# A change to a kernel

A Trainium2 kernel in raw Bass for eight cores. Each change is traced through the code before it is run; then its result is given, and at the end why.

## The inputs

From the reference program:

~~~python
D_MODEL = 1024
BATCH = 8
SEQ = 8192
DEPTH = 1
EPS = 1e-6
D_FF = 2816
A_WIDTH = 1024
A_GROUPS = 8
A_GROUP_DIM = A_WIDTH // A_GROUPS
A_CHUNK = 128
B_HEADS = 4
B_KEY_DIM = D_MODEL // 2
B_VAL_DIM = D_MODEL
B_HEAD_K = B_KEY_DIM // B_HEADS
B_HEAD_V = B_VAL_DIM // B_HEADS
B_GATE_RANK = 16
B_GATE_TAU = 16.0
B_CHUNK = 64
IN_SIZES = (A_WIDTH, A_WIDTH,
            B_KEY_DIM, B_KEY_DIM,
            B_VAL_DIM, B_VAL_DIM,
            B_GATE_RANK,
            2 * D_MODEL)
D_IN = sum(IN_SIZES)
kernel_name = "hybrid_gmlp_gla_macaron_block"
def setup_inputs(seed: int = 0) -> dict:
    key = jax.random.key(seed)
    ks = iter(jax.random.split(key, 32))
    L = DEPTH
    def w(shape, fan_in):
        return jax.random.normal(next(ks), shape, jnp.float32) * fan_in ** -0.5
    def gain(shape):
        return 1.0 + 0.1 * jax.random.normal(next(ks), shape, jnp.float32)
    def small(shape, scale):
        return scale * jax.random.normal(next(ks), shape, jnp.float32)
    return {
        "x": jax.random.normal(next(ks), (BATCH, SEQ, D_MODEL), jnp.float32),
        "ffn1_norm": gain((L, D_MODEL)),
        "ffn1_w_in": w((L, D_MODEL, 2 * D_FF), D_MODEL),
        "ffn1_w_out": w((L, D_FF, D_MODEL), D_FF),
        "mix_norm": gain((L, D_MODEL)),
        "w_in": w((L, D_MODEL, D_IN), D_MODEL),
        "b_gate": small((L, 2 * D_MODEL), 0.1),
        "a_ln_gain": gain((L, A_WIDTH)),
        "a_ln_bias": small((L, A_WIDTH), 0.02),
        "a_w_s": w((L, A_GROUPS, A_CHUNK, A_CHUNK), A_CHUNK),
        "a_b_s": gain((L, A_GROUPS, A_CHUNK)),
        "b_w_alpha": w((L, B_GATE_RANK, B_KEY_DIM), B_GATE_RANK),
        "b_b_alpha": small((L, B_KEY_DIM), 0.5),
        "b_head_norm": gain((L, B_HEADS, B_HEAD_V)),
        "w_proj_a": w((L, A_WIDTH, D_MODEL), A_WIDTH),
        "w_proj_b": w((L, B_VAL_DIM, D_MODEL), B_VAL_DIM),
        "w_o": w((L, D_MODEL, D_MODEL), D_MODEL),
        "ffn2_norm": gain((L, D_MODEL)),
        "ffn2_w_in": w((L, D_MODEL, 2 * D_FF), D_MODEL),
        "ffn2_w_out": w((L, D_FF, D_MODEL), D_FF),
        "final_norm": gain((D_MODEL,)),
    }
~~~

## The kernel

This version passes the check below. Parts that the changes do not touch are left out, as marked.

~~~python
import numpy as np
from contextlib import ExitStack
import concourse.bass as bass
import concourse.mybir as mybir
from concourse.bass_utils import run_bass_kernel_spmd
F32 = mybir.dt.float32
BF16 = mybir.dt.bfloat16
AF = mybir.ActivationFunctionType
ALU = mybir.AluOpType
AX = mybir.AxisListType
D = 1024
DFF = 2816
NF = DFF // 128
T = 512
SEQ = 8192
EPS = 1e-6
QSCALE = 128 ** -0.5
NRING = 4
PAD = 128
C_U, C_VA, C_Q, C_K, C_VB, C_R, C_ALR, C_G = 0, 1024, 2048, 2560, 3072, 4096, 5120, 5136
MW_NAMES = ["k", "q", "vb0", "vb1", "va0", "va1", "r0", "r1", "u0", "u1",
            "g0", "p0", "g1", "p1", "g2", "p2", "g3", "p3", "wo0", "wo1"]
# ... lines 23 to 38 stand in the diff
    "t_attn": ("sc_mm", "kv_mm", "o_mm", "kt_mm", "ss_mm"),
    "t_gate": ("g_mm", "pa_mm", "pb_mm"),
}
SEMAPHORE = {name: group for group, names in SHARED.items() for name in names}
class Signals:
    def __init__(self, nc, es, known):
        self.nc, self.es, self.known = nc, es, known
        self.sems, self.count, self.found = {}, {}, {}
    def sem(self, name):
        if name not in self.sems:
            self.sems[name] = self.es.enter_context(self.nc.semaphore(name))
            self.count[name] = 0
        return self.sems[name]
    def up(self, name, *key):
        group = SEMAPHORE.get(name, name)
        s = self.sem(group)
        self.count[group] += 1
        self.found[(name,) + key] = (group, self.count[group])
        return s, 1
    def dma(self, name, *key):
        s = self.sem(name)
        self.count[name] += 16
        self.found[(name,) + key] = (name, self.count[name])
        return s, 16
    def same(self, new, old):
        self.found[new] = self.found[old]
    def at(self, name, *key):
        if self.known is None:
            return self.sem("counting"), 1
        name, value = self.known[(name,) + key]
        return self.sem(name), value
    def put(self, key, what):
        self.found[key] = what
    def get(self, *key):
        return 0 if self.known is None else self.known[key]
def write_program(nc, es, S, n_pass):
    LAST = n_pass - 1
    def dram_in(name, shape):
        return nc.dram_tensor(name, list(shape), F32, kind="ExternalInput").ap()
    x_d = dram_in("x", (n_pass, 4, 128, 2 * T))
# ... lines 79 to 82 left out
        "f2i": dram_in("w_f2i", (11, 128, 4096)),
        "f2o": dram_in("w_f2o", (8, 128, NF * 128)),
    }
    wf_d = dram_in("w_first", (2, 8, 128, 512))
    walr_d = dram_in("walr", (128, 256))
    cols_d = dram_in("cols", (128, 96))
    wst_d = dram_in("wst", (128, 1024))
    bs_d = dram_in("bs_bc", (128, 1024))
    wal_d = dram_in("wal4", (128, 512))
    umask_d = dram_in("umask", (128, 128))
    y_d = nc.dram_tensor("y", [n_pass, 4, 128, 2 * T], F32, kind="ExternalOutput").ap()
    w_scr = {k: nc.dram_tensor("s_" + k, [v.shape[0], 128, v.shape[2] + PAD], BF16, kind="Internal").ap()
             for k, v in w_src.items()}
    def sb(name, shape, dt):
        return es.enter_context(nc.sbuf_tensor("sb_" + name, list(shape), dt))
    X = [sb(f"x{i}", (128, 8, T), F32) for i in range(3)]
    H = [sb(f"h{i}", (128, 8, T), BF16) for i in range(2)]
    Bt = sb("Bt", (128, NF, T), BF16)
    uT = sb("uT", (128, 8, T), BF16)
    mt = sb("mt", (128, 8, T), BF16)
    vbm = sb("vbm", (128, 8, 512), BF16)
    ogT = sb("ogT", (128, 8, T), BF16)
    kptm = sb("kptm", (128, 4, 4, 128), BF16)
    EE = sb("EE", (128, 8192), BF16)
    ring = sb("ring", (128, NRING, 4096), BF16)
    ta = sb("ta", (128, 4, T), F32)
    tq = sb("tq", (128, 2, T), F32)
    acc = sb("acc", (128, T), F32)
    rstd = sb("rstd", (128, T), F32)
    tabA = sb("tabA", (128, 8, 128), F32)
    Tst = sb("Tst", (128, 4, 256), F32)
    WsTm = sb("WsTm", (128, 8, 128), BF16)
    wal4 = sb("wal4", (128, 512), BF16)
    walr = sb("walr", (128, 8, 32), BF16)
    alr = sb("alr", (128, T), BF16)
    mask1 = sb("mask1", (128, 128), BF16)
    ones_b = sb("ones_b", (128, 128), BF16)
    ident = sb("ident", (128, 128), BF16)
    smask = sb("smask", (128, T), BF16)
# ... lines 122 to 129 stand in the diff
    eps_c = cols[:, 60:61]
    one_c = cols[:, 61:62]
    bgh = small[:, 0:16]
    negh = small[:, 16:32]
    dcol = small[:, 32:48]
    nba = small[:, 48:52]
    def bn6(s):
# ... lines 137 to 144 stand in the diff
        return Gf[:, s * 1024 + half * 512:s * 1024 + half * 512 + 512]
    def G2(s):
        return Gf[:, s * 1024:s * 1024 + 1024]
    def E1(h):
        return EEf[:, 1024 * h:1024 * h + 512]
    def E2(h):
        return EEf[:, 1024 * h + 512:1024 * h + 1024]
    def Sbf(s):
        return EE[:, 1024 * s:1024 * s + 1024]
    def scm(s):
        return EE[:, 4096 + 512 * s:4096 + 512 * s + 512]
    def Gt(t):
        return Gf[:, 512 * t:512 * t + 512]
    def rh(h):
        return EEf[:, 2048 + 512 * h:2048 + 512 * h + 512]
    def sp_t(m):
        return EEf[:, 512 * (m % 4):512 * (m % 4) + 512]
# ... lines 162 to 167 left out
    Td = {"uT": uT[:], "mt": mt[:], "vbm": vbm[:],
          "ogT": ogT[:],
          "kptm": kptm[:].rearrange("p h s n -> p h (s n)"),
          "EE": EE[:].rearrange("p (c n) -> p c n", c=16)}
    hid = {0: [Bt[:, c, :] for c in range(NF)],
           1: [Td[n][:, c, :] for n, k in (("uT", 8), ("mt", 8), ("vbm", 6)) for c in range(k)],
           2: [Td["vbm"][:, 6, :], Td["vbm"][:, 7, :]] + [Td["ogT"][:, c, :] for c in range(8)] +
# ... lines 175 to 180 left out
    wst = EEf[:, 0:1024]
    wm = EEf[:, 1024:2048]
# ... lines 183 to 201 left out
    def tensor_program(e):
        held = [None] * 8
        turn = [0]
        def bank(mm, key, freed):
            b = turn[0] % 8
            turn[0] += 1
            if held[b]:
                e.wait_ge(*S.at(*held[b]))
            held[b] = freed
            S.put(("bank", mm) + key, b)
            return b
# ... lines 213 to 267 left out
        def ws_sums(part):
            for half in range(2):
                if part == 0:
                    wsb.append(bank("ws_sum", (half,), ("tabA",)))
                e.wait_ge(*S.at("ws_part", part))
# ... lines 273 to 294 left out
        def k_transposed(p, s):
            b = bank("kt_mm", (p, s), ("kt", p, s))
            e.wait_ge(*S.at("k_dec", p, 3))
            if p == 0:
                e.wait_ge(*S.at("ident"))
            for h in range(4):
                ins = e.transpose(ps[b][:].bitcast(BF16)[:, 128 * h:128 * h + 128], kp(h)[:, tok(s)], ident[:])
# ... lines 302 to 320 left out
        def attn_out(p, t):
            h, vh = divmod(t, 2)
            o = (h % 2) * 256 + vh * 128
            b = bank("o_mm", (p, t), ("og", p, t))
            for s in range(4):
                if t == 0:
                    e.wait_ge(*S.at("scm", p, s))
                    e.wait_ge(*S.at("sbf", p, s, 3))
                e.matmul(ps[b][:, tok(s)], vbm[:, 2 * s + h // 2, o:o + 128], scm(s)[:, col(h)], start=True, stop=False)
                ins = e.matmul(ps[b][:, tok(s)], Sbf(s)[:, 128 * t:128 * t + 128], qo(h)[:, tok(s)], start=False,
# ... lines 331 to 337 stand in the diff
                    ins = e.matmul(ps[b][32 * h:32 * h + 32, :], ones_b[:, 0:32], ogT[:, 2 * h + vh, :],
                                   start=vh == 0, stop=vh == 1, tile_position=(0, 32 * h))
            ins.then_inc(*S.up("ss_mm", p))
        def mixer(p, hi):
            uk, uq = (p, "mw", MW["k"]), (p, "mw", MW["q"])
            W = weights(uk)
            for h in range(4):
                b = bank("k_mm", (p, h), ("k_dec", p, h))
                for kc in range(8):
                    if h == 0:
# ... lines 348 to 362 left out
            k_transposed(p, 2)
            kv(p, 0)
            scores(p, 2)
            k_transposed(p, 3)
            tok_pair(p, hi, 2, ("vb0", "vb1"), "vb_mm", "vb")
            kv(p, 1)
            scores(p, 3)
            tok_pair(p, hi, 3, ("vb0", "vb1"), "vb_mm", "vb")
            kv(p, 2)
            tok_pair(p, hi, 0, ("va0", "va1"), "va_mm", "va")
# ... lines 373 to 386 stand in the diff
                b = bank("sp_mm", (p, m), ("sp", p, m))
                e.wait_ge(*S.at("ln", p, 3))
                for s in range(4):
                    ins = e.matmul(ps[b][:, tok(s)], uT[:, m, tok(s)], WsTm[:, m, :])
                ins.then_inc(*S.up("sp_mm", p, m))
                b = bank("u_mm", (p, m), ("u_gelu", p, m))
                rows(ps[b][:], W, col(m % 4), lambda kc: H[hi][:, kc, :]).then_inc(*S.up("u_mm", p, m))
                unit_done(u, "u_mm", p, m)
            for m in range(8):
                j, jj = divmod(m, 2)
# ... lines 397 to 410 left out
                for kc in range(8):
                    if m == 0 and kc in (0, 6, 7):
                        e.wait_ge(*S.at("og_t", p, {0: 5, 6: 6, 7: 7}[kc]))
                    ins = e.matmul(ps[b][:], W[:, kc, col(2 + jj)], ogT[:, kc, :], start=kc == 0, stop=kc == 7)
# ... lines 415 to 456 left out
        def ffn_out(f, blk, tag, kind, dec=None):
# ... lines 458 to 461 left out
        e.wait_ge(*S.at("zero"))
# ... lines 463 to 530 left out
    def scalar_program(e):
        table = [None]
        turn = [0]
        def tables(*names):
            if table[0] not in names:
                table[0] = names[0]
                e.preload_act_table_set(TAB_SET[names[0]])
# ... lines 538 to 560 left out
        def silu_a(blk, c):
            tables("silu")
            i = S.get("tp", blk, c)
            e.wait_ge(*S.at("in_scaled", blk, c))
            e.activation(out=ta[:, i, :], in_=ta[:, i, :], func=AF.Silu).then_inc(*S.up("in_silu", blk, c))
        def decay_head(blk, h):
            t = temp("dec", (blk, h), ("scan", blk, h))
            tables("exp")
            e.wait_ge(*S.at("dec_mm", blk, h))
            e.activation(out=t, in_=ps[S.get("bank", "dec_mm", blk, h)][:], func=AF.Exp, scale=-1.0,
                         bias=nba[:, h:h + 1]).then_inc(*S.up("dec_exp", blk, h))
            e.wait_ge(*S.at("dec_exp", blk, h))
            e.activation(out=t, in_=t, func=AF.Ln, bias=one_c).then_inc(*S.up("dec_ln", blk, h))
        def decay_exp(blk, h):
            tables("exp")
            e.wait_ge(*S.at("scan", blk, h))
            e.activation(out=E1(h), in_=E2(h), func=AF.Exp, scale=-1.0 / 16.0).then_inc(*S.up("e1", blk, h))
            e.wait_ge(*S.at("e1", blk, h))
            e.activation(out=E2(h), in_=E2(h), func=AF.Exp, scale=1.0 / 16.0).then_inc(*S.up("e2", blk, h))
        def vb(p, s, half):
            e.wait_ge(*S.at("vb_mm", p, s, half))
            e.copy(out=vbm[:, 2 * s + half, :], in_=ps[S.get("bank", "vb_mm", p, s, half)][:]).then_inc(
                *S.up("vb", p, s, half))
        def k_copy(p, s):
            e.wait_ge(*S.at("kt_mm", p, s))
            e.copy(out=kptm[:, :, s, :], in_=ps[S.get("bank", "kt_mm", p, s)][:].bitcast(BF16)[:, 0:512].rearrange(
                "p (h n) -> p h n", h=4)).then_inc(*S.up("kt", p, s))
        def state(p, s):
            for h in range(4):
                e.wait_ge(*S.at("t_new", p, s, h))
                e.activation(out=Sbf(s + 1)[:, 256 * h:256 * h + 256], in_=Tst[:, h, :], func=AF.Copy,
                             scale=dcol[:, 4 * h + s:4 * h + s + 1]).then_inc(*S.up("sbf", p, s + 1, h))
        def va(p, s, half):
            tables("gelu")
            e.wait_ge(*S.at("va_mm", p, s, half))
            e.activation(out=Gv(s, half), in_=ps[S.get("bank", "va_mm", p, s, half)][:], func=AF.Gelu).then_inc(
                *S.up("va", p, s, half))
        def o_square(p, t):
# ... lines 599 to 604 stand in the diff
            e.wait_ge(*S.at("r_mm", p, t))
            e.activation(out=tile, in_=ps[S.get("bank", "r_mm", p, t)][:], func=AF.Tanh, scale=0.5).then_inc(
                *S.up("r_tanh", p, t))
        def u_gelu(p, m):
            t = temp("u", (p, m), ("u", p, m))
            tables("gelu")
            e.wait_ge(*S.at("u_mm", p, m))
            e.activation(out=t, in_=ps[S.get("bank", "u_mm", p, m)][:], func=AF.Gelu).then_inc(*S.up("u_gelu", p, m))
        def g_tanh(p, m, br):
            t = temp("g", (p, m, br), ("merged", p, m))
            tables("gelu", "silu")
            e.wait_ge(*S.at("g_mm", p, m, br))
            e.activation(out=t, in_=ps[S.get("bank", "g_mm", p, m, br)][:], func=AF.Tanh,
                         bias=bgh[:, 8 * br + m:8 * br + m + 1], scale=0.5).then_inc(*S.up("g_tanh", p, m, br))
        def silu(f, blk, c):
            t = temp("f", (f, blk, c), ("gated", f, blk, c))
            tables("silu")
            e.wait_ge(*S.at("fa_mm", f, blk, c))
            e.activation(out=t, in_=ps[S.get("bank", "fa_mm", f, blk, c)][:], func=AF.Silu).then_inc(
                *S.up("silu", f, blk, c))
        def norm_squares(kind, blk):
            for c in range(8):
# ... lines 627 to 635 left out
                yield
# ... lines 637 to 642 left out
        tables("exp")
        e.wait_ge(*S.at("sum0", 7))
        e.activation(out=rstd[:], in_=ps[S.get("bank", "sum0")][:], func=AF.Ln, bias=eps_c, scale=1.0 / D).then_inc(
            *S.up("ln0"))
        e.wait_ge(*S.at("ln0"))
        e.activation(out=rstd[:], in_=rstd[:], func=AF.Exp, scale=-0.5).then_inc(*S.up("rstd0"))
# ... lines 649 to 672 left out
        for p in range(n_pass):
            early, last = p < 2, p == LAST
            fill = norm_squares("MX", 1) if p == 0 else norm_squares("F2", 0) if p == 1 else iter(())
            for _ in fill:
# ... lines 677 to 679 left out
            else:
                e.wait_ge(*S.at("t_zero"))
# ... lines 682 to 688 left out
            vb(p, 1, 1)
            k_copy(p, 2)
            k_copy(p, 3)
            state(p, 0)
            vb(p, 2, 0)
            vb(p, 2, 1)
            state(p, 1)
            vb(p, 3, 0)
            vb(p, 3, 1)
            state(p, 2)
# ... lines 699 to 707 stand in the diff
                u_gelu(p, m)
            for m in range(8):
                g_tanh(p, m, 0)
                g_tanh(p, m, 1)
                next(fill, None)
                next(fill, None)
                if p == 0 and m >= 5:
                    decay_head(1, m - 5)
                    decay_exp(1, m - 5)
            if p == 0:
# ... lines 718 to 720 left out
            if p == 1:
                silu("F2", 0, 0)
                for c in range(1, NF):
                    silu("F2", 0, c)
                    if c == 1:
                        fill = norm_squares("MX", 2)
                    next(fill, None)
                    next(fill, None)
                nxt = 2
            elif not last:
                fill = norm_squares("F2", p - 1)
                for c in range(NF):
                    silu("F1", p + 1, c)
                    if c > 0:
                        next(fill, None)
                        next(fill, None)
# ... lines 737 to 741 left out
            else:
                fill = norm_squares("F2", p)
                silu("F2", p - 1, 0)
                for c in range(1, NF):
                    silu("F2", p - 1, c)
                    next(fill, None)
                    next(fill, None)
# ... lines 749 to 753 left out
            fill = norm_squares("FIN", p - 1)
            next(fill)
            for h in range(4):
                decay_head(nxt, h)
                decay_exp(nxt, h)
                next(fill)
            for _ in fill:
# ... lines 761 to 764 left out
        for half in range(2):
# ... lines 766 to 770 left out
            tables("exp")
            e.wait_ge(*S.at("end_sum", half))
            e.activation(out=rstd[:, tk], in_=ps[S.get("bank", "end_sum", half)][:, 0:256], func=AF.Ln, bias=eps_c,
                         scale=1.0 / D).then_inc(*S.up("end_ln", half))
            e.wait_ge(*S.at("end_ln", half))
            e.activation(out=rstd[:, tk], in_=rstd[:, tk], func=AF.Exp, scale=-0.5).then_inc(*S.up("end_rstd", half))
    def vector_program(e):
        fill = [iter(())]
        norms = [0]
        tp = [0]
        def step(n=1):
            for _ in range(n):
                next(fill[0], None)
        def flush():
            for _ in fill[0]:
                pass
        def sq_add(kind, blk, c):
# ... lines 788 to 790 left out
            e.tensor_tensor(out=acc[:], in0=acc[:], in1=tq[:, c % 2, :], op=ALU.add).then_inc(
                *S.up("sq_add", kind, blk, c))
        def sums_to_pool(kind, blk, t):
# ... lines 794 to 799 left out
            e.tensor_reduce(out=R[:, 0:16], in_=t.rearrange("p (t n) -> p t n", t=16), axis=AX.X,
                            op=ALU.add).then_inc(*S.up("rs_part", n))
# ... lines 802 to 806 left out
            e.tensor_reduce(out=rq[0:32, 64:80], in_=R[0:32, :].rearrange("p (q t) -> p t q", q=4), axis=AX.X,
                            op=ALU.add).then_inc(*S.up("rs_sum", kind, blk))
        def scale_from_pool(kind, blk, t):
            e.wait_ge(*S.at("rs_pow", kind, blk))
# ... lines 811 to 814 left out
            e.transpose(out=t.rearrange("p (t n) -> p t n", t=16),
                        in_=rq[:, 64:80].unsqueeze(2).to_broadcast([128, 16, 32])).then_inc(*S.up("rstd", kind, blk))
        def norm(kind, blk, hi=None):
            x = X[buf(blk)]
            for c in range(1, 8):
                sq_add(kind, blk, c)
                yield
            sums_to_pool(kind, blk, rstd[:])
            yield
            yield
            yield
            scale_from_pool(kind, blk, rstd[:])
            yield
            e.wait_ge(*S.at("rstd", kind, blk))
            for c in range(8):
                dst = x[:, c, :] if hi is None else H[hi][:, c, :]
                e.scalar_tensor_tensor(out=dst, in0=x[:, c, :], scalar=cols[:, CN[kind] + c:CN[kind] + c + 1],
                                       in1=rstd[:], op0=ALU.mult, op1=ALU.mult).then_inc(*S.up("norm_h", kind, blk, c))
                if hi is not None or c % 2:
                    yield
        def raw_h(blk, c, arrived):
            e.wait_ge(*S.at(*arrived))
            e.tensor_scalar(out=Hx[blk][:, c, :], in0=X[blk][:, c, :], scalar1=cols[:, c:c + 1], scalar2=None,
                            op0=ALU.mult).then_inc(*S.up("raw_h", blk, c))
        def cast_piece(j, c):
            e.wait_ge(*S.at(f"wf{c}", j))
            e.tensor_copy(out=ring[:, j, 512 * c:512 * c + 512], in_=EEf[:, 512 * c:512 * c + 512]).then_inc(
                *S.up("w_cast", j, c))
        def in_scale(blk, c):
# ... lines 844 to 847 left out
            e.tensor_tensor(out=ta[:, i, :], in0=ps[S.get("bank", "in_a", blk, c)][:], in1=rs0[blk],
                            op=ALU.mult).then_inc(*S.up("in_scaled", blk, c))
        def in_gate(blk, c):
            e.wait_ge(*S.at("in_silu", blk, c))
            e.wait_ge(*S.at("in_b", blk, c))
            e.tensor_tensor(out=hid[blk][c], in0=ps[S.get("bank", "in_b", blk, c)][:],
                            in1=ta[:, S.get("tp", blk, c), :], op=ALU.mult).then_inc(*S.up("in_gated", blk, c))
        def row_a(m, blk):
# ... lines 856 to 858 left out
            e.tensor_tensor(out=ta[:, i, :], in0=ps[S.get("bank", "row_a", blk, m)][:], in1=rs0[blk],
                            op=ALU.mult).then_inc(*S.up("row_a_scaled", blk, m))
            e.wait_ge(*S.at("row_a_scaled", blk, m))
            e.scalar_tensor_tensor(out=X[blk][:, m, :], in0=ta[:, i, :], scalar=0.5, in1=X[blk][:, m, :],
                                   op0=ALU.mult, op1=ALU.add).then_inc(*S.up("row_a_out", blk, m))
        def alr_copy(blk):
            e.wait_ge(*S.at("alr_mm", blk))
            e.tensor_copy(out=alr[:], in_=ps[S.get("bank", "alr_mm", blk)][:]).then_inc(*S.up("alr", blk))
        def scan(blk, h):
            e.wait_ge(*S.at("dec_ln", blk, h))
            e.tensor_tensor_scan(out=E2(h), data0=smask[:], data1=ta[:, S.get("ta", "dec", blk, h), :], initial=0.0,
                                 op0=ALU.mult, op1=ALU.add).then_inc(*S.up("scan", blk, h))
# ... lines 871 to 874 left out
        def x_row(done, mm, mmkey, dst):
            e.wait_ge(*S.at(mm, *mmkey))
            e.scalar_tensor_tensor(out=dst, in0=ps[S.get("bank", mm, *mmkey)][:], scalar=0.5, in1=dst,
                                   op0=ALU.mult, op1=ALU.add).then_inc(*S.up(*done))
        def gated(f, blk, c):
            e.wait_ge(*S.at("silu", f, blk, c))
            e.wait_ge(*S.at("fb_mm", f, blk, c))
            e.tensor_tensor(out=Bt[:, c, :], in0=ps[S.get("bank", "fb_mm", f, blk, c)][:],
                            in1=ta[:, S.get("ta", "f", f, blk, c), :], op=ALU.mult).then_inc(
                                *S.up("gated", f, blk, c))
        def score_mask(p, s):
            e.wait_ge(*S.at("sc_mm", p, s))
            e.tensor_tensor(out=scm(s).rearrange("p (h n) -> p h n", h=4),
                            in0=ps[S.get("bank", "sc_mm", p, s)][:].rearrange("p (h n) -> p h n", h=4),
                            in1=mask1[:].unsqueeze(1).to_broadcast([128, 4, 128]), op=ALU.mult).then_inc(
                                *S.up("scm", p, s))
        def state(p, s):
            for h in range(4):
# ... lines 893 to 897 left out
                e.scalar_tensor_tensor(out=Tst[:, h, :], in0=Tst[:, h, :], scalar=sc,
                                       in1=ps[S.get("bank", "kv_mm", p, s, h // 2)][:, o:o + 256],
                                       op0=ALU.mult, op1=ALU.add).then_inc(*S.up("t_new", p, s, h))
# ... lines 901 to 907 left out
        def ln_apply(p, s):
            e.wait_ge(*S.at("ln_pow", p, s))
            e.tensor_scalar(out=uT[:, :, tok(s)], in0=G2(s).rearrange("p (g n) -> p g n", g=8),
                            scalar1=mv(s)[:, 0:1], scalar2=mv(s)[:, 1:2], op0=ALU.subtract,
                            op1=ALU.mult).then_inc(*S.up("ln", p, s))
        def r_gated(p, t):
            tile = ta[:, S.get("ta", "r", p, t), :]
            e.wait_ge(*S.at("r_tanh", p, t))
            e.scalar_tensor_tensor(out=tile, in0=tile, scalar=1.0, in1=ps[S.get("bank", "r_mm", p, t)][:], op0=ALU.add,
                                   op1=ALU.mult).then_inc(*S.up("r_gated", p, t))
            e.wait_ge(*S.at("r_gated", p, t))
            e.wait_ge(*S.at("o_sq", p, t))
# ... lines 920 to 947 stand in the diff
                                   in0=ps[S.get("bank", "sp_mm", p, m)][:].rearrange("p (s n) -> p s n", s=4),
                                   scalar=cols[:, CN_LG + m:CN_LG + m + 1],
                                   in1=tabA[:, m, :].unsqueeze(1).to_broadcast([128, 4, 128]),
                                   op0=ALU.mult, op1=ALU.add).then_inc(*S.up("sp", p, m))
        def u_gated(p, m):
            e.wait_ge(*S.at("u_gelu", p, m))
            e.wait_ge(*S.at("sp", p, m))
            e.tensor_tensor(out=uT[:, m, :], in0=ta[:, S.get("ta", "u", p, m), :], in1=sp_t(m),
                            op=ALU.mult).then_inc(*S.up("u", p, m))
        def branch(p, m, br):
            name, mm = ("pa", "pa_mm") if br == 0 else ("pb", "pb_mm")
            t = ta[:, S.get("ta", "g", p, m, br), :]
            e.wait_ge(*S.at("g_tanh", p, m, br))
            e.wait_ge(*S.at(mm, p, m))
            e.scalar_tensor_tensor(out=t, in0=t, scalar=1.0, in1=ps[S.get("bank", mm, p, m)][:], op0=ALU.add,
                                   op1=ALU.mult).then_inc(*S.up(name, p, m))
        def merge(p, m):
            e.wait_ge(*S.at("pa", p, m))
            e.wait_ge(*S.at("pb", p, m))
            e.tensor_tensor(out=mt[:, m, :], in0=ta[:, S.get("ta", "g", p, m, 0), :],
                            in1=ta[:, S.get("ta", "g", p, m, 1), :], op=ALU.add).then_inc(*S.up("merged", p, m))
        def mix_rows(p):
            for m in range(8):
                x_row(("x_mix", p, m), "wo_mm", (p, m), X[buf(p)][:, m, :])
                step()
        e.memset(ring[:, 3, 0:512], 0.0).then_inc(*S.up("zero"))
        e.memset(ones_b[:], 1.0)
        e.memset(negh, -0.5).then_inc(*S.up("negh"))
# ... lines 976 to 1014 left out
                in_gate(blk, c)
        def constants():
            e.memset(smask[:], 1.0).then_inc(*S.up("smask_1"))
            e.wait_ge(*S.at("smask_1"))
            e.memset(smask[:].rearrange("p (s n) -> p s n", s=4)[:, :, 0:1], 0.0)
            e.wait_ge(*S.at("c_walr"))
            e.tensor_copy(out=walr[:].rearrange("p k n -> p (k n)"), in_=walr_st)
            e.wait_ge(*S.at("c_wal"))
            e.tensor_copy(out=wal4[:], in_=wal_st)
            e.wait_ge(*S.at("c_umask"))
            e.tensor_copy(out=mask1[:], in_=u_st)
# ... lines 1026 to 1033 stand in the diff
            yield
            e.wait_ge(*S.at("c_wst"))
            e.tensor_tensor(out=wm.rearrange("p (g n) -> p g n", g=8), in0=wst.rearrange("p (g n) -> p g n", g=8),
                            in1=u_st.unsqueeze(1).to_broadcast([128, 8, 128]), op=ALU.mult).then_inc(*S.up("wm", 0))
            e.wait_ge(*S.at("wm", 0))
            e.tensor_copy(out=WsTm[:].rearrange("p g n -> p (g n)"), in_=wm)
            for part in range(3):
                if part:
                    e.wait_ge(*S.at("ws_sum", part - 1))
                    e.wait_ge(*S.at("wm", part))
                e.tensor_copy(out=hi_st, in_=wm).then_inc(*S.up("ws_part", part))
                if part < 2:
                    e.wait_ge(*S.at("ws_part", part))
                    e.tensor_tensor(out=wm, in0=wm, in1=hi_st, op=ALU.subtract).then_inc(*S.up("wm", part + 1))
                yield
            e.wait_ge(*S.at("ws_sum", 2))
            e.wait_ge(*S.at("c_bs"))
            for g in range(8):
                ins = e.scalar_tensor_tensor(
                    out=tabA[:, g, :], in0=ps[S.get("bank", "ws_sum", g // 4)][:, (g % 4) * 128:(g % 4) * 128 + 128],
                    scalar=cols[:, CN_LB + g:CN_LB + g + 1], in1=tabA[:, g, :], op0=ALU.mult, op1=ALU.add)
            ins.then_inc(*S.up("tabA"))
            yield
# ... lines 1057 to 1067 left out
        def rest(kind, blk, hi):
            x = X[buf(blk)]
            sums_to_pool(kind, blk, rstd[:])
            yield
            scale_from_pool(kind, blk, rstd[:])
            e.wait_ge(*S.at("rstd", kind, blk))
            yield
            for c in range(8):
                e.scalar_tensor_tensor(out=H[hi][:, c, :], in0=x[:, c, :],
                                       scalar=cols[:, CN[kind] + c:CN[kind] + c + 1], in1=rstd[:], op0=ALU.mult,
                                       op1=ALU.mult).then_inc(*S.up("norm_h", kind, blk, c))
            yield
        fill[0] = rest("MX", 0, 0)
        step()
        row_a(6, 1)
        step()
        step()
# ... lines 1085 to 1094 left out
        e.memset(Tst[:].rearrange("p h n -> p (h n)"), 0.0).then_inc(*S.up("t_zero"))
# ... lines 1096 to 1100 left out
        for p in range(n_pass):
            early, last = p < 2, p == LAST
            if p == 0:
                fill[0] = norm("MX", 1, 1)
            elif p == 1:
                fill[0] = norm("F2", 0, 1 - hp)
            for h in range(4):
                e.wait_ge(*S.at("k_mm", p, h))
                e.wait_ge(*S.at("e2", p, h))
                e.tensor_tensor(out=kp(h), in0=ps[S.get("bank", "k_mm", p, h)][:], in1=E2(h), op=ALU.mult).then_inc(
                    *S.up("k_dec", p, h))
                step()
            for h in range(4):
                e.wait_ge(*S.at("q_mm", p, h))
                e.scalar_tensor_tensor(out=qo(h), in0=ps[S.get("bank", "q_mm", p, h)][:], scalar=QSCALE, in1=E1(h),
                                       op0=ALU.mult, op1=ALU.mult).then_inc(*S.up("q_dec", p, h))
                step()
            step(2)
            score_mask(p, 0)
            score_mask(p, 1)
            step(2)
            state(p, 0)
            score_mask(p, 2)
            step(2)
            state(p, 1)
            score_mask(p, 3)
            step(2)
            state(p, 2)
            step()
            ln_stats(p, 0)
            state(p, 3)
            ln_apply(p, 0)
            for s in range(1, 4):
                step(2)
                ln_stats(p, s)
                ln_apply(p, s)
# ... lines 1137 to 1149 stand in the diff
                branch(p, m, 0)
                step(2)
                branch(p, m, 1)
                merge(p, m)
                step(1 if m > 3 else 0)
                if p == 0 and m == 3:
                    alr_copy(1)
                if p == 0 and m >= 5:
                    scan(1, m - 5)
                    chunk_decay(1, m - 5)
            flush()
# ... lines 1161 to 1166 left out
            if p == 1:
                gated("F2", 0, 0)
                mix_rows(1)
                fill[0] = norm("MX", 2, hp)
                for c in range(1, NF):
                    gated("F2", 0, c)
                    step(2)
                flush()
                prev, nxt, hn = 0, 2, hp
            elif not last:
                gated("F1", p + 1, 0)
                mix_rows(p)
                fill[0] = norm("F2", p - 1, hp)
                for c in range(1, NF):
                    gated("F1", p + 1, c)
                    step(2)
                flush()
                fill[0] = norm("MX", p + 1, 1 - hp)
                for m in range(8):
                    x_row(("x_ffn", "F1", p + 1, m), "row_mm", ("F1", p + 1, m), X[buf(p + 1)][:, m, :])
                    if m > 0:
                        step()
                for c in range(NF):
                    gated("F2", p - 1, c)
                    step(2)
                flush()
                prev, nxt = p - 1, p + 1
                hp = 1 - hp
            else:
                gated("F2", p - 1, 0)
                mix_rows(p)
                fill[0] = norm("F2", p, hp)
                for c in range(1, NF):
                    gated("F2", p - 1, c)
                    step(2)
                flush()
                fill[0] = norm("FIN", p - 1)
                for m in range(8):
                    x_row(("x_ffn", "F2", p - 1, m), "row_mm", ("F2", p - 1, m), X[buf(p - 1)][:, m, :])
                    if m > 0:
                        step()
                for c in range(NF):
                    gated("F2", p, c)
                    step(2)
                flush()
                break
            fill[0] = norm("FIN", prev)
            for m in range(8):
# ... lines 1215 to 1217 left out
                if 2 <= m <= 5:
                    scan(nxt, m - 2)
                    chunk_decay(nxt, m - 2)
                    step()
# ... lines 1222 to 1226 left out
        for half in range(2):
            tk = slice(half * 256, half * 256 + 256)
            for m in range(4, 8):
                e.wait_ge(*S.at("end_mm", half, m))
                e.scalar_tensor_tensor(out=x[:, m, tk], in0=ps[S.get("bank", "end_mm", half, m)][:, 0:256], scalar=0.5,
                                       in1=x[:, m, tk], op0=ALU.mult, op1=ALU.add).then_inc(*S.up("x_end", half, m))
# ... lines 1233 to 1235 left out
        for half in range(2):
            tk = slice(half * 256, half * 256 + 256)
            e.wait_ge(*S.at("end_rstd", half))
            for c in range(8):
                e.scalar_tensor_tensor(out=x[:, c, tk], in0=x[:, c, tk], scalar=cols[:, 24 + c:25 + c],
                                       in1=rstd[:, tk], op0=ALU.mult, op1=ALU.mult).then_inc(*S.up("end_h", half, c))
    def end_add(e, half, m):
        tk = slice(half * 256, half * 256 + 256)
        t = ta[:, S.get("ta", "end", half, m), 0:256]
# ... lines 1245 to 1249 left out
        if m < 7:
            e.tensor_tensor(out=acc[:, tk], in0=acc[:, tk], in1=t, op=ALU.add).then_inc(*S.up("end_add", half, m))
        else:
            ins = e.tensor_tensor(out=tq[:, half, :].bitcast(BF16)[:, 0:256], in0=acc[:, tk], in1=t, op=ALU.add)
            ins.then_inc(*S.up("end_add", half, 7))
            S.same(("end_sq", half), ("end_add", half, 7))
    def gpsimd_program(e):
        convs = [("mw", j) for j in range(20)] + [("f2i", j) for j in range(11)] + [("f2o", j) for j in range(8)]
        made = [0]
        def convert(n, *after):
            for _ in range(n):
# ... lines 1261 to 1270 left out
                ins.then_inc(*S.dma(f"cv{i % 8}", i))
                S.same(("cv", kind, j), (f"cv{i % 8}", i))
        def cast_load(i):
# ... lines 1274 to 1279 left out
            e.dma_start(out=ring[:, s, 0:n], in_=w_src[u[1]][u[2]]).then_inc(*S.dma(f"wc{s}", i))
            S.same(("w_in",) + u, (f"wc{s}", i))
        def row_scale(kind, blk):
            r = rq[0:32, 64:80]
            e.wait_ge(*S.at("rs_sum", kind, blk))
            e.tensor_scalar(out=r, in0=r, scalar1=1.0 / D, scalar2=EPS, op0=ALU.mult, op1=ALU.add).then_inc(
                *S.up("rs_mean", kind, blk))
            e.wait_ge(*S.at("rs_mean", kind, blk))
            e.tensor_tensor(out=r, in0=r, in1=negh[0:32, :], op=ALU.pow).then_inc(*S.up("rs_pow", kind, blk))
        def inv_sqrt(ap, add, n, ready, done):
            e.wait_ge(*S.at(*ready))
            e.tensor_scalar(out=ap, in0=ap, scalar1=add, scalar2=None, op0=ALU.add).then_inc(*S.up("var_eps", *done))
            e.wait_ge(*S.at("var_eps", *done))
            e.tensor_tensor(out=ap, in0=ap, in1=negh[:, 0:n], op=ALU.pow).then_inc(*S.up(*done))
        e.wait_ge(*S.at("negh"))
# ... lines 1295 to 1310 left out
        for p in range(n_pass):
# ... lines 1312 to 1316 left out
            else:
                row_scale("FIN", p - 2)
            if early:
                convert(2, "kv_mm", p, 2, 1)
            inv_sqrt(mv(0)[:, 1:2], EPS, 1, ("mv", p, 0), ("ln_pow", p, 0))
            for h in range(4):
                e.wait_ge(*S.at("t_new", p, 3, h))
                e.tensor_scalar(out=Tst[:, h, :], in0=Tst[:, h, :], scalar1=dcol[:, 4 * h + 3:4 * h + 4], scalar2=1.0,
                                op0=ALU.mult, op1=ALU.mult).then_inc(*S.up("t_scaled", p, h))
            for s in range(1, 4):
# ... lines 1327 to 1337 stand in the diff
            if p == 1:
                row_scale("MX", 2)
            elif p > 1 and not last:
                row_scale("F1", p + 1)
                row_scale("F2", p - 1)
                row_scale("MX", p + 1)
            elif last:
                row_scale("F2", p - 1)
                row_scale("F2", p)
                row_scale("FIN", p - 1)
    def sync_program(e):
        at_ = [0]
        def keep(i):
# ... lines 1351 to 1356 left out
            e.dma_start(out=w_scr[u[1]][u[2]][:, 0:n], in_=ring[:, i % NRING, 0:n]).then_inc(
                *S.dma(f"ws{i % NRING}", i))
            S.same(("kept",) + u, (f"ws{i % NRING}", i))
        seen = set()
        def load_to(*upto):
            while at_[0] <= place[upto]:
# ... lines 1363 to 1370 left out
                if u[1:] not in seen:
                    seen.add(u[1:])
# ... lines 1373 to 1376 left out
                e.dma_start(out=ring[:, i % NRING, 0:n], in_=w_scr[u[1]][u[2]][:, 0:n]).then_inc(
                    *S.dma(f"w{i % NRING}", i))
                S.same(("w_in",) + u, (f"w{i % NRING}", i))
        def load_x(blk):
            for q in range(4):
                if blk > 2:
                    e.wait_ge(*S.at(f"y{buf(blk)}{q}", blk - 3))
                e.dma_start(out=X[buf(blk)][:, 2 * q:2 * q + 2, :].rearrange("p c n -> p (c n)"),
                            in_=x_d[blk, q]).then_inc(*S.dma(f"x{buf(blk)}{q}", blk))
                S.same((f"x{buf(blk)}{q}", blk), (f"x{buf(blk)}{q}", blk))
        def store_y(blk):
            for q in range(4):
                e.wait_ge(*S.at("norm_h", "FIN", blk, 2 * q + 1))
                e.dma_start(out=y_d[blk, q], in_=X[buf(blk)][:, 2 * q:2 * q + 2, :].rearrange("p c n -> p (c n)")
                            ).then_inc(*S.dma(f"y{buf(blk)}{q}", blk))
        e.dma_start(out=cols[:], in_=cols_d).then_inc(*S.dma("c_cols"))
        for c in range(8):
            e.dma_start(out=X[0][:, c, :], in_=x_d[0, c // 2, :, (c % 2) * T:(c % 2) * T + T]).then_inc(
                *S.dma(f"xp0{c}"))
            e.dma_start(out=EEf[:, 512 * c:512 * c + 512], in_=wf_d[0, c]).then_inc(*S.dma(f"wf{c}", 0))
        for c in range(8):
            e.dma_start(out=X[1][:, c, :], in_=x_d[1, c // 2, :, (c % 2) * T:(c % 2) * T + T]).then_inc(
                *S.dma(f"xp1{c}"))
        load_x(2)
        e.dma_start(out=tabA[:].rearrange("p g n -> p (g n)"), in_=bs_d).then_inc(*S.dma("c_bs"))
        for c in range(8):
            e.wait_ge(*S.at("w_cast", 0, c))
            e.dma_start(out=EEf[:, 512 * c:512 * c + 512], in_=wf_d[1, c]).then_inc(*S.dma(f"wf{c}", 1))
# ... lines 1405 to 1407 left out
        e.dma_start(out=wst, in_=wst_d).then_inc(*S.dma("c_wst"))
        e.dma_start(out=u_st, in_=umask_d).then_inc(*S.dma("c_umask"))
        e.dma_start(out=walr_st, in_=walr_d).then_inc(*S.dma("c_walr"))
        e.dma_start(out=wal_st, in_=wal_d).then_inc(*S.dma("c_wal"))
# ... lines 1412 to 1431 left out
        for half in range(2):
            tk = slice(half * 256, half * 256 + 256)
            for q in range(4):
                e.wait_ge(*S.at("end_h", half, 2 * q + 1))
                e.dma_start(out=y_d[LAST, q].rearrange("p (c n) -> p c n", c=2)[:, :, tk],
                            in_=X[buf(LAST)][:, 2 * q:2 * q + 2, tk]).then_inc(*S.dma(f"yl{half}{q}"))
# ... lines 1438 to 1449 left out
def build_nc(n_tok=SEQ):
    assert n_tok % T == 0 and n_tok // T >= 4
    known = None
    for _ in range(2):
        nc = bass.Bass("TRN2", target_bir_lowering=False)
        with ExitStack() as es:
            S = Signals(nc, es, known)
            write_program(nc, es, S, n_tok // T)
        known = S.found
    return nc
def _colmat(v):
    v = np.asarray(v, np.float32).reshape(-1, 128)
    return v.T
def _tiles(w, cols):
    w = w[:, cols]
    k = w.shape[0] // 128
    return w.reshape(k, 128, -1).transpose(1, 0, 2).reshape(128, -1)
def make_in_maps(inputs, n_tok=SEQ, n_cores=8):
    f = lambda k: np.ascontiguousarray(np.asarray(inputs[k], np.float32))
    n_pass = n_tok // T
    ar = np.arange
    cols = np.zeros((128, 96), np.float32)
    cols[:, 0:8] = _colmat(f("ffn1_norm")[0])
    cols[:, 8:16] = _colmat(f("mix_norm")[0])
    cols[:, 16:24] = _colmat(f("ffn2_norm")[0])
    cols[:, 24:32] = _colmat(f("final_norm"))
    cols[:, 32:48] = _colmat(f("b_gate")[0])
    cols[:, 48:56] = _colmat(f("b_head_norm")[0])
    cols[:, 60] = EPS
    cols[:, 61] = 1.0
    cols[:, 64:72] = _colmat(f("a_ln_gain")[0])
    cols[:, 72:80] = _colmat(f("a_ln_bias")[0])
    cols[:, 80:84] = _colmat(f("b_b_alpha")[0])
# ... lines 1483 to 1511 left out
    shared = {
# ... lines 1513 to 1519 left out
        "cols": cols, "wst": wst, "bs_bc": bs, "wal4": wal.reshape(128, 512),
# ... lines 1521 to 1524 left out
    for c in range(n_cores):
        m = dict(shared)
        m["x"] = np.ascontiguousarray(
            x[c, :n_tok, :].reshape(n_pass, T, 4, 2, 128).transpose(0, 2, 4, 3, 1).reshape(n_pass, 4, 128, 2 * T))
        maps.append(m)
    return maps
def unpack(ys, n_tok=SEQ):
    n_pass = n_tok // T
    return np.stack([np.asarray(y, np.float32).reshape(n_pass, 4, 128, 2, T).transpose(0, 4, 1, 3, 2)
# ... lines 1534 to 1543 left out
~~~

## The check

Each version is built for the chip and then run in the instruction-level simulator with its race detector on. The run must end, and the outputs must be finite and agree with the reference within bounds. A version can fail by a data race, a semaphore race, a deadlock, NaN or inf, wrong values, a read of memory that it has not written, or a refusal by the build. The simulator fills memory that was never written with NaN and refuses most reads of bytes that still belong to an earlier tile.

## Change 1, to the kernel above

~~~diff
--- before.py
+++ after.py
@@ -23,16 +23,16 @@
 MW = {n: i for i, n in enumerate(MW_NAMES)}
 TAB_SET = {"exp": "natural_log_exp_and_others", "silu": "silu_and_others", "gelu": "gelu_and_others"}
 SHARED = {
-    "v_setup": ("zero", "negh", "smask_1", "wm", "ws_part", "nba", "tabA", "t_zero", "ident", "hg8"),
+    "v_setup": ("zero", "negh", "smask_1", "wm", "ws_part", "nba", "tabA", "t_zero", "ident", "hgh"),
     "v_norm": ("sums_read", "rs_part", "rs_moved", "rs_sum", "rs_spread", "rstd"),
     "v_first": ("in_scaled", "in_gated", "row_a_scaled", "row_a_out"),
     "v_ln": ("bn", "mv", "ln"),
     "v_merge": ("pa", "pb", "merged"),
-    "v_head": ("ss_t", "ss_spread", "ss_row"),
     "v_end": ("x_end", "end_add", "end_h"),
+    "s_head": ("ss_ln", "ss_rs"),
     "s_decay": ("dec_exp", "dec_ln", "e1", "e2"),
     "s_norm": ("sq0", "ln0", "rstd0", "end_square", "end_ln", "end_rstd"),
-    "p_pow": ("rs_mean", "rs_pow", "var_eps", "ln_pow", "ss_eps", "ss_pow"),
+    "p_pow": ("rs_mean", "rs_pow", "var_eps", "ln_pow"),
     "t_first": ("in_a", "in_b", "row_a", "sum0", "ws_sum"),
     "t_decay": ("alr_mm", "dec_mm"),
     "t_end": ("end_mm", "end_sum"),
@@ -122,8 +122,7 @@
     cols = sb("cols", (128, 96), F32)
     small = sb("small", (128, 176), F32)
     rq = sb("rq", (128, 80), F32)
-    rs4 = sb("rs4", (128, 64), F32)
-    ssp_t = sb("ssp", (128, 16), F32)
+    rs = sb("rs", (128, T), F32)
     ps = [es.enter_context(nc.psum_tensor(f"ps{b}", [128, 512], F32)) for b in range(8)]
     CN = {"F1": 0, "MX": 8, "F2": 16, "FIN": 24}
     CN_BG, CN_HG, CN_LG, CN_LB, CN_BA = 32, 48, 64, 72, 80
@@ -137,8 +136,7 @@
         return small[:, 56 + 24 * s:68 + 24 * s]
     def mv(s):
         return small[:, 68 + 24 * s:70 + 24 * s]
-    hg8 = small[:, 152:160]
-    ssp = ssp_t[:]
+    hgh = small[:, 152:160]
     Gf = Bt[:].rearrange("p c n -> p (c n)").bitcast(F32)
     EEf = EE[:].bitcast(F32)
     def Gv(s, half):
@@ -331,7 +329,7 @@
                                stop=True)
             ins.then_inc(*S.up("o_mm", p, t))
         def head_sums(p):
-            b = bank("ss_mm", (p,), ("ss_t", p))
+            b = bank("ss_mm", (p,), ("ss_ln", p))
             for vh in range(2):
                 for h in range(4):
                     e.wait_ge(*S.at("o_sq", p, 2 * h + vh))
@@ -373,14 +371,18 @@
             kv(p, 3)
             for s in range(1, 4):
                 tok_pair(p, hi, s, ("va0", "va1"), "va_mm", "va")
+            attn_out(p, 0)
+            attn_out(p, 1)
             for t in range(8):
-                attn_out(p, t)
+                if t < 6:
+                    attn_out(p, t + 2)
+                if t == 6:
+                    head_sums(p)
                 u = (p, "mw", MW[f"r{t // 4}"])
                 W = weights(u)
                 b = bank("r_mm", (p, t), ("r_gated", p, t))
                 rows(ps[b][:], W, col(t % 4), lambda kc: H[hi][:, kc, :]).then_inc(*S.up("r_mm", p, t))
                 unit_done(u, "r_mm", p, t)
-            head_sums(p)
             for m in range(8):
                 u = (p, "mw", MW[f"u{m // 4}"])
                 W = weights(u)
@@ -599,6 +601,20 @@
             e.wait_ge(*S.at("o_mm", p, t))
             e.activation(out=ogT[:, t, :], in_=ps[S.get("bank", "o_mm", p, t)][:], func=AF.Square).then_inc(
                 *S.up("o_sq", p, t))
+        def head_scale(p):
+            tables("exp")
+            e.wait_ge(*S.at("ss_mm", p))
+            if p:
+                for h in range(4):
+                    e.wait_ge(*S.at(f"rh{h}", p - 1))
+            e.activation(out=rs[:], in_=ps[S.get("bank", "ss_mm", p)][:], func=AF.Ln, bias=eps_c,
+                         scale=1.0 / 256.0).then_inc(*S.up("ss_ln", p))
+            e.wait_ge(*S.at("ss_ln", p))
+            e.activation(out=rs[:], in_=rs[:], func=AF.Exp, scale=-0.5).then_inc(*S.up("ss_rs", p))
+            e.wait_ge(*S.at("ss_rs", p))
+            for h in range(4):
+                e.dma_start(out=rh(h), in_=rs[32 * h:32 * h + 1, :].to_broadcast([128, T])).then_inc(
+                    *S.dma(f"rh{h}", p))
         def r_tanh(p, t):
             tile = temp("r", (p, t), ("og", p, t))
             tables("gelu", "silu")
@@ -699,9 +715,13 @@
             for s in range(4):
                 va(p, s, 0)
                 va(p, s, 1)
+            o_square(p, 0)
+            o_square(p, 1)
             for t in range(8):
-                o_square(p, t)
+                if t < 6:
+                    o_square(p, t + 2)
                 r_tanh(p, t)
+            head_scale(p)
             if p >= 2:
                 fill = norm_squares("F1", p + 1) if not last else norm_squares("F2", p - 1)
             for m in range(8):
@@ -920,28 +940,11 @@
             e.wait_ge(*S.at("ln", p, t // 2))
             e.tensor_tensor(out=Gt(t), in0=ps[S.get("bank", "o_mm", p, t)][:], in1=tile, op=ALU.mult).then_inc(
                 *S.up("og", p, t))
-        def head_scale(p):
-            e.wait_ge(*S.at("ss_mm", p))
-            e.transpose(out=rh(3), in_=ps[S.get("bank", "ss_mm", p)][:]).then_inc(*S.up("ss_t", p))
-            yield
-            e.wait_ge(*S.at("ss_pow", p))
-            for h in range(4):
-                for q in range(4):
-                    ins = e.tensor_copy(out=rs4[32 * q:32 * q + 32, 16 * h:16 * h + 16],
-                                        in_=ssp[32 * h:32 * h + 32, :])
-            ins.then_inc(*S.up("ss_spread", p))
-            yield
-            e.wait_ge(*S.at("ss_spread", p))
-            for h in range(4):
-                e.transpose(out=rh(h).rearrange("p (t n) -> p t n", t=16),
-                            in_=rs4[:, 16 * h:16 * h + 16].unsqueeze(2).to_broadcast([128, 16, 32])).then_inc(
-                                *S.up("ss_row", p, h))
-                yield
-            for t in range(8):
-                e.wait_ge(*S.at("ss_row", p, t // 2))
-                e.scalar_tensor_tensor(out=ogT[:, t, :], in0=Gt(t), scalar=hg8[:, t:t + 1], in1=rh(t // 2),
-                                       op0=ALU.mult, op1=ALU.mult).then_inc(*S.up("og_t", p, t))
-                yield
+        def o_scaled(p, t):
+            e.wait_ge(*S.at(f"rh{t // 2}", p))
+            e.wait_ge(*S.at("og", p, t))
+            e.scalar_tensor_tensor(out=ogT[:, t, :], in0=Gt(t), scalar=hgh[:, t:t + 1], in1=rh(t // 2),
+                                   op0=ALU.mult, op1=ALU.mult).then_inc(*S.up("og_t", p, t))
         def spatial(p, m):
             e.wait_ge(*S.at("sp_mm", p, m))
             e.scalar_tensor_tensor(out=sp_t(m).rearrange("p (s n) -> p s n", s=4),
@@ -1026,8 +1029,8 @@
             e.tensor_copy(out=ident[:, 0:1], in_=u_st[:, 0:1])
             e.tensor_tensor(out=ident[:, 1:128], in0=u_st[:, 1:128], in1=u_st[:, 0:127], op=ALU.subtract).then_inc(
                 *S.up("ident"))
-            e.tensor_scalar(out=hg8, in0=cols[:, CN_HG:CN_HG + 8], scalar1=8.0, scalar2=None, op0=ALU.mult).then_inc(
-                *S.up("hg8"))
+            e.tensor_scalar(out=hgh, in0=cols[:, CN_HG:CN_HG + 8], scalar1=0.5, scalar2=None, op0=ALU.mult).then_inc(
+                *S.up("hgh"))
             e.tensor_scalar(out=bgh, in0=cols[:, CN_BG:CN_BG + 16], scalar1=0.5, scalar2=None, op0=ALU.mult)
             e.tensor_scalar(out=nba, in0=cols[:, CN_BA:CN_BA + 4], scalar1=-1.0, scalar2=None, op0=ALU.mult).then_inc(
                 *S.up("nba"))
@@ -1137,13 +1140,13 @@
             flush()
             for t in range(8):
                 r_gated(p, t)
-            fill[0] = head_scale(p)
-            step()
             for m in range(8):
                 spatial(p, m)
                 u_gated(p, m)
-                step(2 if m else 1)
-            flush()
+                if m > 2:
+                    o_scaled(p, m - 3)
+            for t in range(5, 8):
+                o_scaled(p, t)
             if p >= 2:
                 fill[0] = norm("F1", p + 1, 1 - hp) if not last else norm("F2", p - 1, 1 - hp)
             for m in range(8):
@@ -1327,11 +1330,6 @@
                 inv_sqrt(mv(s)[:, 1:2], EPS, 1, ("mv", p, s), ("ln_pow", p, s))
             if early:
                 convert(1, "va_mm", p, 3, 1)
-            e.wait_ge(*S.at("ss_t", p))
-            e.tensor_scalar(out=ssp, in0=rh(3).rearrange("p (t n) -> p t n", t=16)[:, :, 0], scalar1=256 * EPS,
-                            scalar2=None, op0=ALU.add).then_inc(*S.up("ss_eps", p))
-            e.wait_ge(*S.at("ss_eps", p))
-            e.tensor_tensor(out=ssp, in0=ssp, in1=negh, op=ALU.pow).then_inc(*S.up("ss_pow", p))
             if early:
                 for m in range(8):
                     convert(1, "pb_mm", p, m)
~~~

### Trace

1. Hunks, in order.
 - SHARED: group `v_head` goes, `s_head` = (`ss_ln`, `ss_rs`) comes, `p_pow` loses two names, `hg8` becomes `hgh`.
 - Buffers: `rs4` and `ssp` go, `rs` (128, 512) F32 comes.
 - `head_sums`: the bank is freed by `ss_ln`.
 - Tensor order: `attn_out` runs two ahead of `r_mm`, and `head_sums` runs at t == 6.
 - Scalar: new `head_scale` (Ln, Exp, four DMAs into `rh(h)` on `rh0..rh3`), and `o_square` two ahead.
 - Vector: `head_scale` becomes `o_scaled`, called at m-3 and then for 5..7; `hgh` = 0.5 × gain.
 - Pool: the `ss_eps`/`ss_pow` block goes.

2. Space. The printed `sb` tensors, in bytes per partition:
 - X 49152, H 16384, Bt 22528, uT+mt+vbm+ogT 32768, kptm 4096, EE 16384, ring 32768.
 - ta 8192, tq 4096, acc 2048, rstd 2048, tabA 4096, Tst 4096, WsTm 2048.
 - wal4 1024, walr 512, alr 1024, three 256s, smask 1024, cols 384, small 704, rq 320, rs 2048.

 The sum is 208512, against 206784 before. The Trainium skill's SBUF page gives about 208 KiB usable, so about 4,300 bytes remain. Any tensor allocated in omitted lines is not counted. The printed list fits.

3. Does every name still have a producer? The printed waits on `ss_t`, `ss_spread`, `ss_row` and `ss_pow` were in the removed vector and Pool blocks and in the bank key, and all are gone or renamed. `ss_ln` and `ss_rs` come from scalar. `rh0..rh3` come from `S.dma(f"rh{h}", p)`, stored under (`rh0`, p), which is the key that `S.at(f"rh{t // 2}", p)` uses for t//2 = 0..3. `og_t` is still raised for every t, so the waits at 5, 6, 7 in the pb product resolve.

4. Tensor banks, counted from o0 as allocation 0: o0=0, o1=1, o2=2, r0=3, o3=4, r1=5, o4=6, r2=7, o5=8, r3=9, o6=10, r4=11, o7=12, r5=13, ss=14, r6=15, r7=16, sp0=17, u0=18. Could a bank wait for something later in the tensor queue?
 - o5 (8) reuses o0 and needs `og 0`, which needs r0 (3).
 - r3 (9) needs `og 1`, hence r1 (5).
 - o6 (10) needs `og 2`, hence r2 (7).
 - r4 (11) needs `r_gated 0`.
 - o7 (12) needs `og 3`, hence r3 (9).
 - ss (14) needs `og 4`, hence r4 (11).
 - r7 (16) needs `og 5`, hence r5 (13).
 - u0 (18) needs `og 6`, hence r6 (15).
 - u1 (20) needs `og 7`, hence r7 (16).
 - u2 (22) reuses ss and needs `ss_ln`.

 Each points backwards.

5. Does the scalar queue close a cycle with that? Its order is sq0, sq1, sq2, tanh0, sq3, tanh1, and so on, then sq7, tanh5, tanh6, tanh7, `head_scale`. For sq5 the tensor side needs `og 0`, and tanh0 stands earlier on scalar. For sq6 it needs `og 2`, and tanh2 precedes it. For sq7 it needs `og 3`, and tanh3 precedes it. The temp slot of tanh4, if the four slots of `ta` rotate, needs `og 0`; the body of `temp` is left out. `head_sums` stands before r6 and waits on `o_sq` 0..7. The last of these, sq7, precedes tanh5 and needs only o7 at 12. `head_scale` waits on `ss_mm`, issued at 14. The first u_gelu follows it, and u2's need for `ss_ln` is met by then.

6. Vector order: eight `r_gated`, then spatial/u_gated with `o_scaled(0)` after m=3, `o_scaled(4)` after m=7, and 5, 6, 7 last. `o_scaled(0)` waits on `rh0`, which depends only on `ss_mm` and the scalar steps before u_gelu. Nothing in `head_scale` waits for spatial or u work of the same pass. All eight t are covered, and no wait points forward.

7. Are the DMA writes into `rh` safe? `rh(0)` and `rh(1)` are EEf 2048..3071, which are the bytes of `scm(0..3)` (EE 4096..6143). The readers of `scm` are the `attn_out` matmuls. The chain is `o_mm` → `o_sq` → `ss_mm` → scalar's wait → DMA, so all eight have finished. `rh(2)` and `rh(3)` are E1(3) and E2(3). Their printed readers `k_dec` and `q_dec` precede the score masks on vector, and `scm` is waited on before `o_mm`. `sp_t` is EEf 0..2047, disjoint. Where `kp` and `qo` lie is left out.

8. And after the DMA? `o_scaled` waits for its full 16, so the row has landed. Later overwriters are `scan` (vector, after `o_scaled`), E1 and E2 by scalar after `scan`, and, in the next pass, `score_mask` and the `head_scale` DMAs. In pass 0, `scan(1, 2)` writes E2(2) = EEf 2560..3071, which is `rh(1)`, during the gate loop at m=7, after all `o_scaled`. Ordered: tensor waits on `og_t` 5, 6, 7 in the pb product, and vector waits on `pb_mm` before that scan.

9. Reuse of `rs` across passes. The DMAs of pass p-1 read `rs` asynchronously, so a rewrite by Ln that is not ordered after them would race. `if p:` waits on `rh0..rh3` at p-1, each at 16·p, before Ln. In pass 1 this is 16, in the last (15) it is 240. The same wait puts one DMA at a time on each semaphore, so partial increments of two DMAs cannot mix, the hazard the Trainium skill's DMA page describes.

10. Inside `head_scale`: Ln writes `rs`, waits `ss_ln` at 2p+1, Exp in place, waits `ss_rs` at 2p+2, and only then are the DMAs issued from the scalar sequencer. The increments sit on the engine instructions. One engine raises `s_head`, so no other increment can satisfy the tensor wait.

11. Operands. Ln and Exp both lie in `natural_log_exp_and_others`, which `tables("exp")` selects; u_gelu then selects gelu. The Ln input is all 128 PSUM partitions, and head h's 32 rows are all written, since `ones_b[:, 0:32]` gives M=32. The DMA source is `rs[32h:32h+1, :]` repeated over 128 partitions, F32 to F32 from the scalar queue, without a cast. The Trainium skill's DMA page allows a source to repeat; the rule about a step of one row is for compute engines. Whether `to_broadcast` takes a size-1 partition dim on an SBUF tensor is not shown by a printed line; this is the residual risk.

12. Values. Before: (ss + 256·EPS)^-0.5 × 8·gain. Now: (ss/256 + EPS)^-0.5 × 0.5·gain. The ratio is 16 × 0.5 = 8, so they agree, and 0.5 matches `tanh + 1`. `eps_c` is column 60 = EPS. The argument of Ln is positive.

13. PSUM sharing. The ss bank is now read by scalar alone. An o bank is read by scalar, then by vector after waiting on `o_sq`. `ogT` is rewritten by `o_scaled` only after `rh`, hence after `head_sums` has read the squares. `Gt(t)` is covered by the explicit `og` wait. No conflict remains.

14. Removed Pool steps: `p_pow` is still counted in Pool order, and the converts keep their own waits. Nothing printed relied on the dropped waits for order.

15. Weighing. No fault was found in order, banks, space or arithmetic. The riskiest new access is the asynchronous DMA read of `rs` with its write into `rh`. It is closed by `e.wait_ge(*S.at(f"rh{h}", p - 1))` before Ln and by the `ss_mm` wait for the destination. The remaining doubt is acceptance of the partition broadcast source. The forecast is a pass.

Verdict before the run: it passes the check (chance of passing: 86 in 100).

### Result

The version was refused by the build.

~~~text
ValueError: Cannot broadcast partition dimension for SBTensorHandle or PSumTensorHandle
  line 1455, in build_nc: write_program(nc, es, S, n_tok // T)
  line 1444, in write_program: block.scalar(scalar_program)
  line 724, in scalar_program: head_scale(p)
  line 616, in head_scale: e.dma_start(out=rh(h), in_=rs[32 * h:32 * h + 1, :].to_broadcast([128, T])).then_inc(
~~~

## Trying a fix

Step 11 left this open. The message refuses a partition broadcast: `rs[32 * h:32 * h + 1, :]` has one partition, and `to_broadcast([128, T])` asks for 128. Step 11 also shows each head's 32 rows written alike, so four plain 32-row copies fill `rh(h)`.

~~~diff
--- before.py
+++ after.py
@@ -614,6 +614,7 @@
             e.wait_ge(*S.at("ss_rs", p))
             for h in range(4):
-                e.dma_start(out=rh(h), in_=rs[32 * h:32 * h + 1, :].to_broadcast([128, T])).then_inc(
-                    *S.dma(f"rh{h}", p))
+                for q in range(4):
+                    e.dma_start(out=rh(h)[32 * q:32 * q + 32, :], in_=rs[32 * h:32 * h + 32, :]).then_inc(
+                        *S.dma(f"rh{h}", p))
         def r_tanh(p, t):
             tile = temp("r", (p, t), ("og", p, t))
~~~

Source and destination are now both (32, 512), without a broadcast. Each `rh{h}` gains 64 a pass, and the last `S.dma` call records 64·(p + 1), so both waits need all four copies. The next pass's increments come after the scalar wait for the previous total, so no partial count passes. No space is added. The risk left is a fault that the refusal hid, in the left-out buffers or `temp`. Chance of passing: 86 in 100.

The patched version passed the check.

The run confirms that sixteen 32-row copies build and pass; the version was not run on a chip. The patch cures the fault and keeps the change's order and per-head waits; it gives up one DMA per head for four. One sentence of the fix overstates: step 11 does not show the 32 rows "written alike"; it says only that they "are all written". They are alike because `e.memset(ones_b[:], 1.0)` makes all 32 stationary columns equal.

## Why change 1 failed

The deciding rule is the builder's: an SBUF or PSUM access pattern may not grow its partition dimension by a broadcast. It applies while the program is built, and a DMA source is no exception. The earlier kernel was protected because it broadcast later dimensions only, as in `mask1[:].unsqueeze(1).to_broadcast([128, 4, 128])`, where dim 0 stays 128.

On a chip. The build refuses this version, so no program exists and nothing reaches a chip.

The trace in hindsight. Step 11 let the fault through. It quoted `rs[32h:32h+1, :]` "repeated over 128 partitions", passed it on the ground that a DMA source may repeat, and left whether `to_broadcast` takes it as "residual risk"; step 15 then forecast a pass. Permission to repeat a source is one question, and whether the builder lets an SBUF pattern express that repeat over partitions is another. The printed `to_broadcast` calls of the earlier kernel all leave dim 0 alone; this was the first to grow it, so the suspicion was visible, though the exact rule is given only by the message.

The same step held the material for the repair: `ones_b[:, 0:32]` gives each head 32 written rows, so a source of 32 partitions was already there.

Step 2's recount holds: 208512 bytes, about 4,300 below the usable space of about 208 KiB, for the printed tensors. The patched version adds no tensor. It keeps the bank and queue order that steps 4 to 6 trace and passes; on each `rh{h}` it raises step 9's count from 16·p to 64·p.

To carry over. When a change grows dim 0 of an SBUF or PSUM tensor's access pattern by `to_broadcast`, treat it as refused by the builder, even as a DMA source. A page's permission to repeat a source does not show that an on-chip access pattern can express it.
